# Mixing stage: rebalancing convolution and softmax scaling across engines, resizing the key-stack buffer, and reordering the four branches' phases

A Trainium2 kernel in Tile, reviewed for correctness before it was run.

## The reference

~~~python
import math
import jax
import jax.numpy as jnp
from jax import lax
import numpy as np
D_MODEL = 1024
BATCH = 1
SEQ = 256
DEPTH = 2
CTX_LEN = 256
GRID_W = 64
HEAD_DIM = 64
ROPE_BASE = 10000.0
Q_BLOCK = 128
EPS = 1e-6
N_MOD = 9
N_BRANCH = 4
BRANCH_W = D_MODEL // 2
A_Q_HEADS = BRANCH_W // HEAD_DIM
A_KV_HEADS = 2
A_GROUP = A_Q_HEADS // A_KV_HEADS
B_CH = BRANCH_W
CONV_W = 31
C_HEADS = BRANCH_W // (2 * HEAD_DIM)
C_V_DIM = 2 * HEAD_DIM
D_GROUPS = 4
D_GROUP_CH = BRANCH_W // D_GROUPS
D_FF = 256 * ((8 * D_MODEL // 3 + 255) // 256)
ATTN_SCALE = HEAD_DIM ** -0.5
IN_SIZES = (A_Q_HEADS * HEAD_DIM, A_KV_HEADS * HEAD_DIM, A_KV_HEADS * HEAD_DIM,
            2 * B_CH,
            C_HEADS * 2 * HEAD_DIM, C_HEADS * 2 * HEAD_DIM, C_HEADS * C_V_DIM,
            D_GROUPS * D_GROUP_CH,
            N_BRANCH * D_MODEL)
IN_COLS = sum(IN_SIZES)
kernel_name = 'hybrid_prefix_dit_block'
def rms_norm(x, g):
    xf = x.astype(jnp.float32)
    y = xf * lax.rsqrt(jnp.mean(xf * xf, axis=-1, keepdims=True) + EPS)
    return (y * g.astype(jnp.float32)).astype(x.dtype)
def layer_norm(x, g, b):
    xf = x.astype(jnp.float32)
    mu = jnp.mean(xf, axis=-1, keepdims=True)
    xc = xf - mu
    var = jnp.mean(xc * xc, axis=-1, keepdims=True)
    return (xc * lax.rsqrt(var + EPS) * g.astype(jnp.float32) + b.astype(jnp.float32)).astype(x.dtype)
def modulate(x, shift, scale):
    return x * (1 + scale) + shift
def adaln(cond, w, b):
    m = jax.nn.silu(cond) @ w + b
    return m.reshape(cond.shape[0], N_MOD, 1, D_MODEL)
def swiglu(x, w1, w3, w2):
    return (jax.nn.silu(x @ w1) * (x @ w3)) @ w2
def half_ffn(h, shift, scale, gate, g, w1, w3, w2):
    n = modulate(rms_norm(h, g), shift, scale)
    return h + 0.5 * gate * swiglu(n, w1, w3, w2)
def split_cols(z):
    offs, acc = [], 0
    for s in IN_SIZES[:-1]:
        acc += s
        offs.append(acc)
    return jnp.split(z, offs, axis=-1)
def axial_rope_tables(n_tokens):
    rows = n_tokens // GRID_W
    row = jnp.broadcast_to(jnp.arange(rows)[:, None], (rows, GRID_W)).reshape(-1).astype(jnp.float32)
    col = jnp.broadcast_to(jnp.arange(GRID_W)[None, :], (rows, GRID_W)).reshape(-1).astype(jnp.float32)
    half = HEAD_DIM // 2
    inv = ROPE_BASE ** (-jnp.arange(0, half, 2, dtype=jnp.float32) / half)
    ang_r = row[:, None] * inv
    ang_c = col[:, None] * inv
    ang = jnp.concatenate([ang_r, ang_r, ang_c, ang_c], axis=-1)
    return jnp.cos(ang), jnp.sin(ang)
def apply_rope(x, cos, sin):
    shape = (x.shape[1],) + (1,) * (x.ndim - 3) + (HEAD_DIM,)
    cos, sin = cos.reshape(shape), sin.reshape(shape)
    x1, x2, x3, x4 = jnp.split(x, 4, axis=-1)
    rot = jnp.concatenate([-x2, x1, -x4, x3], axis=-1)
    return (x * cos + rot * sin).astype(x.dtype)
def blockwise(fn, q, k, v):
    b, s = q.shape[:2]
    nb = s // Q_BLOCK
    qb = jnp.moveaxis(q.reshape((b, nb, Q_BLOCK) + q.shape[2:]), 1, 0)
    out = lax.map(lambda qi: fn(qi, k, v), qb)
    out = jnp.moveaxis(out, 0, 1)
    return out.reshape((b, s) + out.shape[3:])
def gqa_heads(aq, ak, av, qk_g):
    b, t = aq.shape[:2]
    q = rms_norm(aq.reshape(b, t, A_KV_HEADS, A_GROUP, HEAD_DIM), qk_g[0])
    k = rms_norm(ak.reshape(b, t, A_KV_HEADS, HEAD_DIM), qk_g[1])
    v = av.reshape(b, t, A_KV_HEADS, HEAD_DIM)
    return q, k, v
def gqa_attend(q, k, v):
    s = jnp.einsum('bqkgd,btkd->bkgqt', q, k).astype(jnp.float32) * ATTN_SCALE
    p = jax.nn.softmax(s, axis=-1).astype(v.dtype)
    return jnp.einsum('bkgqt,btkd->bqkgd', p, v)
def diff_heads(cq, ck, cv):
    b, t = cq.shape[:2]
    q = cq.reshape(b, t, C_HEADS, 2, HEAD_DIM)
    k = ck.reshape(b, t, C_HEADS, 2, HEAD_DIM)
    v = cv.reshape(b, t, C_HEADS, C_V_DIM)
    return q, k, v
def diff_attend(q, k, v, lam):
    s = jnp.einsum('bqhpd,bthpd->bhpqt', q, k).astype(jnp.float32) * ATTN_SCALE
    p = jax.nn.softmax(s, axis=-1)
    w = (p[:, :, 0] - lam * p[:, :, 1]).astype(v.dtype)
    return jnp.einsum('bhqt,bthe->bqhe', w, v)
def diff_out(o, g, lam_init):
    o = rms_norm(o, g) * (1.0 - lam_init)
    return o.reshape(o.shape[:2] + (BRANCH_W,))
def conv_module(u, conv_w, conv_b, ln_g, ln_b):
    a, g = jnp.split(u, 2, axis=-1)
    y = a * jax.nn.sigmoid(g)
    y = lax.conv_general_dilated(y, conv_w[:, None, :], window_strides=(1,),
                                 padding=[(CONV_W // 2, CONV_W // 2)],
                                 dimension_numbers=('NWC', 'WIO', 'NWC'),
                                 feature_group_count=B_CH) + conv_b
    return jax.nn.silu(layer_norm(y, ln_g, ln_b))
def fourier_mix(u):
    b, t = u.shape[:2]
    z = u.astype(jnp.float32).reshape(b, t, D_GROUPS, D_GROUP_CH)
    f = jnp.fft.fft2(z, axes=(1, 3), norm='ortho').real
    return f.reshape(b, t, BRANCH_W).astype(u.dtype)
def merge(y_a, y_b, y_c, y_d, gate_logits, w_branch, w_out):
    y = jnp.stack([y_a, y_b, y_c, y_d], axis=2)
    proj = jnp.einsum('btnc,ncd->btnd', y, w_branch)
    g = jax.nn.sigmoid(gate_logits.reshape(gate_logits.shape[:2] + (N_BRANCH, D_MODEL)))
    return jnp.einsum('btnd,btnd->btd', g, proj) @ w_out
def token_mixing(n, nc, w_in, qk_norm_a, conv_w, conv_b, conv_ln_g, conv_ln_b,
                 diff_lam, diff_subln_g, w_branch, w_out, lam_init, cos, sin, update_ctx):
    aq, ak, av, bu, cq, ck, cv, du, gl = split_cols(n @ w_in)
    aqc, akc, avc, buc, cqc, ckc, cvc, duc, glc = split_cols(nc @ w_in)
    lp = diff_lam.astype(jnp.float32)
    lam = jnp.exp(jnp.sum(lp[0] * lp[1])) - jnp.exp(jnp.sum(lp[2] * lp[3])) + lam_init
    qa, ka, va = gqa_heads(aq, ak, av, qk_norm_a)
    qa, ka = apply_rope(qa, cos, sin), apply_rope(ka, cos, sin)
    qac, kac, vac = gqa_heads(aqc, akc, avc, qk_norm_a)
    y_a = blockwise(gqa_attend, qa, jnp.concatenate([ka, kac], axis=1), jnp.concatenate([va, vac], axis=1))
    y_a = y_a.reshape(y_a.shape[:2] + (BRANCH_W,))
    qd, kd, vd = diff_heads(cq, ck, cv)
    qd, kd = apply_rope(qd, cos, sin), apply_rope(kd, cos, sin)
    qdc, kdc, vdc = diff_heads(cqc, ckc, cvc)
    y_c = blockwise(lambda qi, k, v: diff_attend(qi, k, v, lam), qd,
                    jnp.concatenate([kd, kdc], axis=1), jnp.concatenate([vd, vdc], axis=1))
    y_c = diff_out(y_c, diff_subln_g, lam_init)
    y_b = conv_module(bu, conv_w, conv_b, conv_ln_g, conv_ln_b)
    y_d = fourier_mix(du)
    y = merge(y_a, y_b, y_c, y_d, gl, w_branch, w_out)
    if not update_ctx:
        return y, None
    y_a_ctx = gqa_attend(qac, kac, vac)
    y_a_ctx = y_a_ctx.reshape(y_a_ctx.shape[:2] + (BRANCH_W,))
    y_c_ctx = diff_out(diff_attend(qdc, kdc, vdc, lam), diff_subln_g, lam_init)
    y_b_ctx = conv_module(buc, conv_w, conv_b, conv_ln_g, conv_ln_b)
    y_d_ctx = fourier_mix(duc)
    y_ctx = merge(y_a_ctx, y_b_ctx, y_c_ctx, y_d_ctx, glc, w_branch, w_out)
    return y, y_ctx
def setup_inputs(seed: int = 0) -> dict:
    key = jax.random.key(seed)
    ks = jax.random.split(key, 21)
    def nrm(k, shape, scale):
        return jax.random.normal(k, shape, jnp.float32) * scale
    return {
        'x': nrm(ks[0], (BATCH, SEQ, D_MODEL), 1.0),
        'c': nrm(ks[1], (BATCH, D_MODEL), 1.0),
        'ctx': nrm(ks[2], (BATCH, CTX_LEN, D_MODEL), 1.0),
        'c_ctx': nrm(ks[3], (D_MODEL,), 1.0),
        'ada_w': nrm(ks[4], (DEPTH, D_MODEL, N_MOD * D_MODEL), 0.5 * D_MODEL ** -0.5),
        'ada_b': nrm(ks[5], (DEPTH, N_MOD * D_MODEL), 0.01),
        'norm_g': 1.0 + nrm(ks[6], (DEPTH, 3, D_MODEL), 0.02),
        'ffn_w1': nrm(ks[7], (DEPTH, 2, D_MODEL, D_FF), D_MODEL ** -0.5),
        'ffn_w3': nrm(ks[8], (DEPTH, 2, D_MODEL, D_FF), D_MODEL ** -0.5),
        'ffn_w2': nrm(ks[9], (DEPTH, 2, D_FF, D_MODEL), D_FF ** -0.5),
        'w_in': nrm(ks[10], (DEPTH, D_MODEL, IN_COLS), D_MODEL ** -0.5),
        'qk_norm_a': 1.0 + nrm(ks[11], (DEPTH, 2, HEAD_DIM), 0.02),
        'conv_w': nrm(ks[12], (DEPTH, CONV_W, B_CH), CONV_W ** -0.5),
        'conv_b': nrm(ks[13], (DEPTH, B_CH), 0.01),
        'conv_ln_g': 1.0 + nrm(ks[14], (DEPTH, B_CH), 0.02),
        'conv_ln_b': nrm(ks[15], (DEPTH, B_CH), 0.01),
        'diff_lam': nrm(ks[16], (DEPTH, 4, HEAD_DIM), 0.1),
        'diff_subln_g': 1.0 + nrm(ks[17], (DEPTH, C_V_DIM), 0.02),
        'w_branch': nrm(ks[18], (DEPTH, N_BRANCH, BRANCH_W, D_MODEL), BRANCH_W ** -0.5),
        'w_out': nrm(ks[19], (DEPTH, D_MODEL, D_MODEL), D_MODEL ** -0.5),
        'final_g': 1.0 + nrm(ks[20], (D_MODEL,), 0.02),
    }
def reference(x, c, ctx, c_ctx, ada_w, ada_b, norm_g, ffn_w1, ffn_w3, ffn_w2, w_in, qk_norm_a,
              conv_w, conv_b, conv_ln_g, conv_ln_b, diff_lam, diff_subln_g, w_branch, w_out, final_g):
    cos, sin = axial_rope_tables(x.shape[1])
    h, hc = x, ctx
    for l in range(DEPTH):
        update_ctx = l < DEPTH - 1
        lam_init = 0.8 - 0.6 * math.exp(-0.3 * l)
        m = adaln(c, ada_w[l], ada_b[l])
        mc = adaln(c_ctx[None, :], ada_w[l], ada_b[l])
        h = half_ffn(h, m[:, 0], m[:, 1], m[:, 2], norm_g[l, 0], ffn_w1[l, 0], ffn_w3[l, 0], ffn_w2[l, 0])
        hc = half_ffn(hc, mc[:, 0], mc[:, 1], mc[:, 2], norm_g[l, 0], ffn_w1[l, 0], ffn_w3[l, 0], ffn_w2[l, 0])
        n = modulate(rms_norm(h, norm_g[l, 1]), m[:, 3], m[:, 4])
        nc = modulate(rms_norm(hc, norm_g[l, 1]), mc[:, 3], mc[:, 4])
        y, y_ctx = token_mixing(n, nc, w_in[l], qk_norm_a[l], conv_w[l], conv_b[l], conv_ln_g[l],
                                conv_ln_b[l], diff_lam[l], diff_subln_g[l], w_branch[l], w_out[l],
                                lam_init, cos, sin, update_ctx)
        h = h + m[:, 5] * y
        h = half_ffn(h, m[:, 6], m[:, 7], m[:, 8], norm_g[l, 2], ffn_w1[l, 1], ffn_w3[l, 1], ffn_w2[l, 1])
        if update_ctx:
            hc = hc + mc[:, 5] * y_ctx
            hc = half_ffn(hc, mc[:, 6], mc[:, 7], mc[:, 8], norm_g[l, 2], ffn_w1[l, 1], ffn_w3[l, 1], ffn_w2[l, 1])
    return rms_norm(h, final_g)
_drawn_inputs = setup_inputs
def setup_inputs(seed=0):
    import zlib
    import numpy as np
    out = dict(_drawn_inputs(seed))
    spreads = {}
    factors = {'ada_b': 3.831,
     'norm_g': 6.366,
     'qk_norm_a': 8.0,
     'conv_b': 30.493,
     'conv_ln_g': 31.728,
     'conv_ln_b': 60.013,
     'diff_lam': 3.535,
     'diff_subln_g': 27.154,
     'final_g': 8.793}
    for name, (base, spread) in spreads.items():
        noise = np.random.default_rng([zlib.crc32(name.encode()), seed]).standard_normal(out[name].shape)
        drawn = base * np.exp(spread * noise) if base else spread * noise
        out[name] = jnp.asarray(drawn.astype(out[name].dtype))
    for name, factor in factors.items():
        out[name] = (out[name] * factor).astype(out[name].dtype)
    return out
~~~

## The kernel before

This version passed the check below.

Parts that the change does not touch are left out, as marked.

~~~python
import math
from contextlib import ExitStack, nullcontext
import numpy as np
import concourse.bacc as bacc
import concourse.bass as bass
import concourse.tile as tile
from concourse import mybir
from concourse.bass_utils import run_bass_kernel_spmd
F32 = mybir.dt.float32
F32R = mybir.dt.float32r
AF = mybir.ActivationFunctionType
ALU = mybir.AluOpType
AX = mybir.AxisListType
E = mybir.EngineType
PSUM = bass.MemoryType.PSUM
L, D, FF = 2, 1024, 2816
DB, FB = D // 128, FF // 128
T = 256
EPS = 1e-6
A_Q, A_K, A_V, B_A, B_G, C_Q, C_K, C_V, D_U, GATE = (
    0, 512, 640, 768, 1280, 1792, 2304, 2816, 3328, 3840)
TAPS = 31
PAD = 15
LAT, CTX, ALL = slice(0, T), slice(T, 2 * T), slice(0, 2 * T)
N_CHUNKS = L * ((2 * 3 * DB * FB + DB * 62 + 16 * DB + 64) // 8 + 72)
def a_cols(j):
    return np.concatenate([np.arange(64 * j, 64 * j + 64), np.arange(256 + 64 * j, 256 + 64 * j + 64)])
SMALL = {}
# ... lines 29 to 36 left out
N_SMALL = _at + 24
CONSTS = {}
# ... lines 39 to 43 left out
N_CONST = _at
EARLY = CONSTS["cos"][0]
def constants():
# ... lines 47 to 55 left out
    ang = np.tile(np.concatenate([row, row, col, col], axis=1).T, (2, 1))
# ... lines 57 to 70 left out
def lambda_init(l):
    return 0.8 - 0.6 * math.exp(-0.3 * l)
def spread(main, *sides):
    total, at = sum(c for c, _ in main), 0.0
    done = [0] * len(sides)
# ... lines 76 to 92 left out
class Build:
    def __init__(self, nc, tc, es, d):
# ... lines 95 to 97 left out
        pool = lambda name, **kw: es.enter_context(tc.tile_pool(name=name, **kw))
# ... lines 99 to 104 left out
        self.small = f.tile([128, N_SMALL], F32, name="small")
        self.const = f.tile([128, EARLY], F32, name="const")
        self.h = f.tile([128, DB, 2 * T], F32, name="h")
        self.nh = f.tile([128, DB, 2 * T], F32R, name="nh")
        self.nl = f.tile([128, DB, 2 * T], F32R, name="nl")
        self.st = f.tile([128, DB, 32], F32, name="st")
        self.mod = [f.tile([128, 72, 2], F32, name=f"mod{l}") for l in range(L)]
        self.lam = [f.tile([128, 4], F32, name=f"lam{l}") for l in range(L)]
        self.eps = f.tile([128, 1], F32, name="eps")
        self.zero = f.tile([128, 1], F32, name="zero")
    def sm(self, *key):
        o, w = SMALL[key if len(key) > 1 else key[0]]
        return self.small[:, o:o + w]
# ... lines 118 to 120 left out
    def temp(self, name, n=512):
        return self.tmp.tile([128, n], F32, tag="t", name=name, bufs=4)
    def held(self, name, n=512):
        return self.tmp.tile([128, n], F32, tag="held", name=name, bufs=2)
    def acc(self, name):
        return self.ps.tile([128, 512], F32, tag="acc", name=name, bufs=2)
    def pair(self, name):
        return self.ps.tile([128, 512], F32, tag="pair", name=name, bufs=2)
    def aux(self, name):
        return self.ps.tile([128, 512], F32, tag="aux", name=name, bufs=4)
    def raw(self, desc, pool=None, tag="raw", bufs=3, soon=True):
        i = len(self.order)
        self.order.append(desc)
        r = (pool or self.wp).tile([128, 1024], F32, tag=tag, name=f"{tag}{i}", bufs=bufs)
# ... lines 135 to 137 left out
    def cut(self, r, low="vector", pool=None, bufs=3, into=None):
        i = len(self.order)
        with self.tc.high_priority():
            if into is None:
                hi, lo = ((pool or self.wp).tile([128, 8, 128], F32R, tag=n, name=f"{n}{i}", bufs=bufs) for n in ("hi", "lo"))
# ... lines 143 to 154 left out
    def mm3(self, out, w, x, start, stop):
# ... lines 156 to 158 left out
        mm(out, w[1], x[0], start=False, stop=stop)
    def split(self, hi, lo, src, scale=1.0):
        nc = self.nc
        nc.scalar.activation(out=hi, in_=src, func=AF.Copy, scale=scale)
# ... lines 163 to 169 left out
    def start(self, pool):
# ... lines 171 to 179 left out
        for gi, group in enumerate(groups):
# ... lines 181 to 186 left out
            raw.append(pool.tile([128, DB, 256 * n], F32, name=f"adaraw{gi}"))
# ... lines 188 to 198 left out
        for cols in (LAT, CTX):
            q = pool.tile([128, DB, T], F32, tag="q", name=f"q{cols.start}", bufs=1)
# ... lines 201 to 235 left out
        c = pool.tile([128, 2, D], F32, tag="q", name="condrow", bufs=1)
        nc.sync.dma_start(out=c, in_=d["cond"])
        nc.scalar.activation(out=c, in_=c, func=AF.Silu)
        self.cond = self.dram.tile([128, 2, D], F32, name="cond", tag="cond", bufs=1)
# ... lines 240 to 296 left out
    def rstd(self, x, n, count, name, heads=1):
# ... lines 298 to 303 left out
        r = self.tmp.tile([128, 8], F32, tag="rs", name=f"{name}_s", bufs=2)
# ... lines 305 to 307 left out
        w = self.tmp.tile([128, 512], F32, tag="rstd", name=f"{name}_w", bufs=1)
# ... lines 309 to 315 left out
    def norm_parts(self, l, which, s, r, pooled=()):
# ... lines 317 to 323 left out
        def start(b):
            t[b] = self.temp(f"nt{b}", T)
            scale, shift = mods(b)
            if b in pooled:
                nc.vector.tensor_tensor(out=t[b], in0=self.h[:, b, cols], in1=r, op=ALU.mult)
                nc.gpsimd.tensor_scalar(out=t[b], in0=t[b], scalar1=scale, scalar2=shift, op0=ALU.mult, op1=ALU.add)
            else:
                nc.vector.scalar_tensor_tensor(out=t[b], in0=self.h[:, b, cols], scalar=scale, in1=r, op0=ALU.mult,
                                               op1=ALU.mult)
        def high(b):
            if b in pooled:
                nc.scalar.activation(out=self.nh[:, b, cols], in_=t[b], func=AF.Copy)
            else:
                nc.scalar.activation(out=self.nh[:, b, cols], in_=t[b], func=AF.Identity, bias=mods(b)[1])
        def low(b):
            hi, lo = self.nh[:, b, cols], self.nl[:, b, cols]
            if b in pooled:
                nc.gpsimd.tensor_tensor(out=lo, in0=t[b], in1=hi.bitcast(F32), op=ALU.subtract)
            else:
                nc.vector.scalar_tensor_tensor(out=lo, in0=t[b], scalar=mods(b)[1], in1=hi.bitcast(F32), op0=ALU.add,
                                               op1=ALU.subtract)
        return start, high, low
# ... lines 346 to 360 left out
    def park(self, cols):
        self.parked = self.dram.tile([DB, 128, 512], F32, name="parked", tag="parked", bufs=1)
        for b in range(DB):
            self.nc.sync.dma_start(out=self.parked[b, :, cols], in_=self.h[:, b, cols])
    def project(self, l, m, b, block, n, x, w, h0=None, warm=False):
        p = self.acc(f"pr{l}{m}{b}")
        for k in range(n):
            self.mm3(p[:, 0:w], block(b, k), [t[:, 0:w] for t in x(k)], k == 0, k == n - 1)
            if k == n - 1:
                self.epilogue(l, m, b, p, slice(0, w), h0)()
                if warm:
                    t = self.tmp.tile([128, 1], F32, tag="warm", name="warm", bufs=1)
# ... lines 373 to 375 left out
    def epilogue(self, l, m, b, p, cols, h0=None):
        h = self.h[:, b]
        for s, c in enumerate((LAT, CTX)):
            if cols.start <= c.start < cols.stop:
                self.nc.vector.scalar_tensor_tensor(out=h[:, c], in0=p[:, c], scalar=self.mod[l][:, m * DB + b, s:s + 1],
                                                    in1=(h if h0 is None else h0)[:, c], op0=ALU.mult, op1=ALU.add)
        return self.square(b, cols)
    def close(self, l, m, last, block, n, x, w, h0s, closing, fill=(), fill_end=None, early=0):
        l2, which, first = closing
        two = lambda i: (self.acc, self.pair) if i < 2 else (self.aux, self.aux)
        banks = {b: [p(f"{n}{l}{m}{b}") for p, n in zip(two(i), ("pr", "prc"))] for i, b in enumerate(reversed(last))}
# ... lines 387 to 394 left out
        for b, k in todo:
            block(b, k)
        raws = [self.raw(c) for c in first]
        self.region = self.tc.manual_schedule(engines={E.PE, E.DVE, E.Activation, E.Pool})
        self.region.__enter__()
        self.first = []
        split = lambda i, low="vector": self.first.append(self.cut(raws[i], low))
        for b, k in todo:
            product(0, b, k)
            if k == n - 1:
                self.epilogue(l, m, b, banks[b][0], LAT, h0s.get(b))()
                if w == T:
                    split(len(self.first), "gpsimd")
        beside = [lambda a=a: product(1, *a) for a in todo] if w > T else list(fill)
        for f in beside[:4]:
# ... lines 410 to 413 left out
        if w == T:
            split(2, "gpsimd")
        elif not early:
            split(0, "gpsimd")
        r = turn()
        for f in beside[8:]:
# ... lines 420 to 436 left out
        if not early:
            split(1)
        split(2, "gpsimd")
        self.after = self.context(l2, which)
    def context(self, l, which):
# ... lines 442 to 446 left out
    def halves(self, banks, widths):
        alone = not self.after
        for part in (LAT, CTX):
            todo = [(i, k) for i, n in enumerate(widths) if n >= part.stop for k in range(DB)]
            for i, k in sorted(todo, key=lambda x: x[1]) if alone else todo:
                self.mm3(banks[i][:, part], self.first[i][k], self.n(k, part), k == 0, k == DB - 1)
                if part is LAT and (i, k) in ((0, 7), (1, 2)) and self.after:
                    self.after.pop(0)()
# ... lines 455 to 458 left out
    def ffn(self, l, j, streams, rounds, closing):
# ... lines 460 to 462 left out
        with self.tc.tile_pool(name=f"ffn{l}{j}", bufs=1) as pool:
            gh = pool.tile([128, FB, w], F32R, name="gh")
            gl = pool.tile([128, FB, w], F32R, name="gl")
            spare = lambda i, name, dt: pool.tile([128, 2, D], dt, tag=f"spare{i}", name=name, bufs=1)
# ... lines 467 to 473 left out
            def column(name, i, key, bank):
                if key in early:
                    return early[key]
                wk = self.column(name, (l, j), np.arange(128 * i, 128 * i + 128))
                p = bank(key)
                for k in range(DB):
                    self.mm3(p[:, cols], wk[k], self.n(k, cols), k == 0, k == DB - 1)
                return p
            def up(i):
# ... lines 483 to 502 left out
            main += [s for b in range(last) for s in stepped(down(b), (8, 8, 6))]
            spread(main[:8])
            if l == j == 0:
                self.lambdas()
            spread(main[8:-3], self.ada_rows(*rounds, spare(0, "cond", F32), spare(1, "prods", F32)) if rounds else ())
            spread(main[-3:])
            if closing:
                self.close(l, m, (DB - 2, DB - 1), block, FB, lambda k: (gh[:, k], gl[:, k]), w, {}, closing, early=4)
    def lambdas(self):
# ... lines 512 to 517 left out
        for l, lam in enumerate(self.lam):
            init = lambda_init(l)
            nc.vector.tensor_reduce(out=lam[:, 0:2], in_=pv[:, 2 * l:2 * l + 2], axis=AX.X, op=ALU.add)
            nc.scalar.activation(out=lam[:, 0:2], in_=lam[:, 0:2], func=AF.Exp)
            nc.vector.tensor_tensor(out=lam[:, 2:3], in0=lam[:, 1:2], in1=lam[:, 0:1], op=ALU.subtract)
            nc.vector.tensor_scalar(out=lam[:, 2:3], in0=lam[:, 2:3], scalar1=-init, scalar2=None, op0=ALU.add)
            nc.vector.tensor_scalar(out=lam[:, 3:4], in0=self.sm("sub_g", l), scalar1=1.0 - init, scalar2=None,
                                    op0=ALU.mult)
    def mixing_first(self, l):
        return [self.columns("w_in", (l,), np.arange(c, c + 128)) for c in (A_K, A_V, B_G)]
    def mixing(self, l, closing):
        nc = self.nc
        S = 2 if l == 0 else 1
# ... lines 531 to 533 left out
        with self.tc.tile_pool(name=f"mix{l}", bufs=2) as mp:
            tl = lambda tag, name, bufs, shape=(128, 512), dt=F32: mp.tile(list(shape), dt, tag=tag, name=name,
                                                                            bufs=bufs)
            early = {"ak": self.pair("ak"), "av": self.pair("av"), "bg0": self.acc("bg0")}
            self.late = mp.tile([128, N_CONST - EARLY], F32, name="late", bufs=1)
# ... lines 539 to 543 left out
            def y_tiles(br, i):
                if (br, i) not in y:
                    y[br, i] = (tl("yh", f"yh{br}{i}", 8, (128, w), F32R), tl("yl", f"yl{br}{i}", 8, (128, w), F32R))
                return y[br, i]
            def win(base, n, name, columns=None):
                if name in early:
                    return early[name]
                wk = self.column("w_in", (l,), np.arange(base, base + 128) if columns is None else columns)
                p = self.acc(name)
                for k in range(DB):
                    self.mm3(p[:, 0:n], wk[k], self.n(k, slice(0, n)), k == 0, k == DB - 1)
                return p
            cw = tl("cw", "cw", 1, (128, 4, TAPS))
            nc.vector.tensor_scalar(out=cw, in0=self.sm("conv_w", l).rearrange("p (i k) -> p i k", k=TAPS),
                                    scalar1=0.5, scalar2=None, op0=ALU.mult)
            conv_out = [tl(f"cv{i}", f"cv{i}", 1, (128, S, T)) for i in range(4)]
            pads, half = {}, {}
            def b_gate(i):
                p = win(B_G + 128 * i, w, f"bg{i}")
                half[i] = self.temp(f"bth{i}")
                nc.scalar.activation(out=half[i][:, 0:w], in_=p[:, 0:w], func=AF.Tanh, scale=0.5)
            def b_value(i):
                p = win(B_A + 128 * i, w, f"ba{i}")
                yp = tl("yp", f"yp{i}", 2, (128, S, T + 2 * PAD))
                nc.gpsimd.memset(yp[:, :, 0:PAD], 0.0)
                nc.gpsimd.memset(yp[:, :, PAD + T:], 0.0)
                nc.vector.scalar_tensor_tensor(out=yp[:, :, PAD:PAD + T],
                                               in0=half[i][:, 0:w].rearrange("p (s t) -> p s t", t=T), scalar=1.0,
                                               in1=p[:, 0:w].rearrange("p (s t) -> p s t", t=T),
                                               op0=ALU.add, op1=ALU.mult)
                pads[i] = yp
            def taps(i, k0, k1):
                o, yp = conv_out[i], pads[i]
                for k in range(k0, k1):
                    x, wk = yp[:, :, k:k + T], cw[:, i, k:k + 1]
                    if k == 0:
                        (nc.gpsimd if i == 1 else nc.vector).tensor_scalar(out=o, in0=x, scalar1=wk, scalar2=self.sm("conv_b", l)[:, i:i + 1],
                                                op0=ALU.mult, op1=ALU.add)
                    elif i == 1:
                        q = tl("tap", f"tap{k}", 1, (128, S, T))
                        nc.gpsimd.tensor_scalar(out=q, in0=x, scalar1=wk, scalar2=self.zero, op0=ALU.mult,
                                                op1=ALU.add)
                        nc.gpsimd.tensor_tensor(out=o, in0=o, in1=q, op=ALU.add)
                    else:
                        nc.vector.scalar_tensor_tensor(out=o, in0=x, scalar=wk, in1=o, op0=ALU.mult, op1=ALU.add)
            cn = {}
            def conv_mean():
                o = [t.rearrange("p s t -> p (s t)") for t in conv_out]
                s = self.temp("cs")
                nc.vector.tensor_tensor(out=s[:, 0:w], in0=o[0], in1=o[1], op=ALU.add)
                for i in (2, 3):
                    nc.vector.tensor_tensor(out=s[:, 0:w], in0=s[:, 0:w], in1=o[i], op=ALU.add)
                ps = self.aux("cmean")
                nc.tensor.matmul(ps[:, 0:w], self.cst("ones"), s[:, 0:w], start=True, stop=True)
                s2 = self.held("cs2")
                for i in range(4):
                    nc.vector.scalar_tensor_tensor(out=o[i], in0=ps[:, 0:w], scalar=-1.0 / 512, in1=o[i],
                                                   op0=ALU.mult, op1=ALU.add)
                    if i == 0:
                        nc.scalar.activation(out=s2[:, 0:w], in_=o[i], func=AF.Square)
                    else:
                        q = self.temp(f"csq{i}")
                        nc.scalar.activation(out=q[:, 0:w], in_=o[i], func=AF.Square)
                        nc.vector.tensor_tensor(out=s2[:, 0:w], in0=s2[:, 0:w], in1=q[:, 0:w], op=ALU.add)
                cn["s2"] = s2
            def conv_rstd():
                cn["r"] = self.rstd(cn["s2"][:, 0:w], w, 512, f"cln{l}")
            def conv_turn():
                cn["r"] = cn["r"]()
            def conv_norm(i):
                o = conv_out[i].rearrange("p s t -> p (s t)")
                nc.vector.tensor_tensor(out=o, in0=o, in1=cn["r"], op=ALU.mult)
                nc.gpsimd.tensor_scalar(out=o, in0=o, scalar1=self.sm("ln_g", l)[:, i:i + 1],
                                        scalar2=self.sm("ln_b", l)[:, i:i + 1], op0=ALU.mult, op1=ALU.add)
                t = self.temp(f"cth{i}")
                nc.scalar.activation(out=t[:, 0:w], in_=o, func=AF.Tanh, scale=0.5)
                nc.vector.scalar_tensor_tensor(out=o, in0=t[:, 0:w], scalar=1.0, in1=o, op0=ALU.add, op1=ALU.mult)
                yh, yl = y_tiles(1, i)
                self.split(yh, yl, o, 0.5)
            fsd, fab = {}, {}
            def f_columns(g):
                p = win(D_U + 128 * g, w, f"du{g}")
                u = self.temp(f"u{g}")
                nc.scalar.activation(out=u[:, 0:w], in_=p[:, 0:w], func=AF.Copy)
                uv = u[:, 0:w].rearrange("p (s e t) -> p s e t", e=2, t=128)
                sd = tl("e", f"sd{g}", 4, (128, S, 2, 128))
                nc.vector.tensor_tensor(out=sd[:, :, 0], in0=uv[:, :, 0], in1=uv[:, :, 1], op=ALU.add)
                nc.vector.tensor_tensor(out=sd[:, :, 1], in0=uv[:, :, 0], in1=uv[:, :, 1], op=ALU.subtract)
                fsd[g] = sd
            def f_channels(g):
                for s in range(S):
                    q = self.aux(f"fa{g}{s}")
                    for e in range(2):
                        nc.tensor.matmul(q[:, 256 * e:256 * e + 256], fsd[g][:, s, e], self.cst("chan"), start=True,
                                         stop=True)
                    a = tl("pt", f"ab{g}{s}", 4, (128, 2, 2, 128))
                    nc.scalar.activation(out=a.rearrange("p e c f -> p (e c f)"), in_=q, func=AF.Copy)
                    fab[g, s] = a
            def f_tokens(g):
                o = self.aux(f"fo{g}")
                for s in range(S):
                    for e, (cn_, sn_) in enumerate((("ce", "se"), ("co", "so"))):
                        v = o[:, 256 * s + 128 * e:256 * s + 128 * e + 128]
                        nc.tensor.matmul(v, fab[g, s][:, e, 0], self.cst(cn_), start=True, stop=False)
                        nc.tensor.matmul(v, fab[g, s][:, e, 1], self.cst(sn_), start=False, stop=True)
                yh, yl = y_tiles(3, g)
                src = o[:, 0:w].rearrange("p (s e r) -> p s r e", s=S, e=2)
                form = lambda a: a.rearrange("p (s r e) -> p s r e", s=S, e=2)
                self.split(form(yh), form(yl), src)
            def rope(t):
                rot = self.temp("rot", T)
                nc.vector.stream_shuffle(out=rot, in_=t[:, LAT], mask=[(i + 16) % 32 for i in range(32)])
                nc.vector.tensor_tensor(out=t[:, LAT], in0=t[:, LAT], in1=self.cst("cos"), op=ALU.mult)
                nc.vector.tensor_tensor(out=rot, in0=rot, in1=self.cst("sin"), op=ALU.mult)
                nc.vector.tensor_tensor(out=t[:, LAT], in0=t[:, LAT], in1=rot, op=ALU.add)
            HALF = ((slice(0, 64), slice(64, 128)), (slice(64, 128), slice(0, 64)))
            def stack_q(t, n, name):
                out = []
                for a, (own, other) in enumerate(HALF):
                    sq = tl("sq", f"{name}{a}", 4, (128, w), F32R)
                    nc.scalar.activation(out=sq[own, 0:n], in_=t[own, 0:n], func=AF.Copy)
                    nc.vector.tensor_tensor(out=sq[other, 0:n], in0=t[own, 0:n], in1=sq[own, 0:n].bitcast(F32),
                                            op=ALU.subtract)
                    out.append(sq)
                return out
            def stack_k(t, name):
                out = []
                for a, (own, other) in enumerate(HALF):
                    kh = tl("kk", f"{name}h{a}", 6, (128, 512), F32R)
                    kl = tl("kk", f"{name}l{a}", 6, (128, 512), F32R)
                    for dst in (own, other):
                        nc.scalar.activation(out=kh[dst], in_=t[own], func=AF.Copy)
                    nc.vector.tensor_tensor(out=kl[own], in0=t[own], in1=kh[own].bitcast(F32), op=ALU.subtract)
                    nc.vector.tensor_copy(out=kl[other], in_=kl[own].bitcast(F32))
                    out.append((kh, kl))
                return out
            def qk_normed(p, n, g, name):
                t, s = self.held(f"{name}t"), self.temp(f"{name}s")
                nc.scalar.activation(out=t[:, 0:n], in_=p[:, 0:n], func=AF.Copy)
                nc.scalar.activation(out=s[:, 0:n], in_=p[:, 0:n], func=AF.Square)
                turn = self.rstd(s[:, 0:n], n, 64, name, 2)
                def finish():
                    nc.vector.scalar_tensor_tensor(out=t[:, 0:n], in0=t[:, 0:n], scalar=g, in1=turn(), op0=ALU.mult,
                                                   op1=ALU.mult)
                    rope(t)
                    return t
                return finish
            def scores(sq, kt, qt, name):
                keys = ALL if qt < 2 else CTX
                nk = keys.stop - keys.start
                qs = slice(128 * qt, 128 * qt + 128)
                p = self.aux(f"s{name}")
                nc.tensor.matmul(p[:, 0:nk], sq[:, qs], kt[0][:, keys], start=True, stop=False)
                nc.tensor.matmul(p[:, 0:nk], sq[:, qs], kt[1][:, keys], start=False, stop=True)
                st = tl("stat", f"st{name}", 4, (128, 2))
                nc.vector.tensor_reduce(out=st[:, 0:1], in_=p[:, 0:nk], axis=AX.X, op=ALU.max, negate=True)
                e = tl("e", f"e{name}", 4)
                nc.scalar.activation(out=e[:, 0:nk], in_=p[:, 0:nk], func=AF.Exp, bias=st[:, 0:1],
                                     accum_out=st[:, 1:2])
                nc.vector.reciprocal(out=st[:, 1:2], in_=st[:, 1:2])
                return e, st, nk
            def scaled(e, nk, by):
                nc.vector.tensor_scalar(out=e[:, 0:nk], in0=e[:, 0:nk], scalar1=by, scalar2=None, op0=ALU.mult)
            def turned(e, nk, name):
                p = self.aux(f"tp{name}")
                for k in range(nk // 128):
                    nc.tensor.transpose(p[:, 128 * k:128 * k + 128], e[:, 128 * k:128 * k + 128], self.cst("ident"))
                t = tl("pt", f"pt{name}", 4)
                nc.scalar.activation(out=t[:, 0:nk], in_=p[:, 0:nk], func=AF.Copy)
                return t
            va = tl("va", "va", 1, (128, 4, 128))
            qg = tl("qg", "qg", 1, (128, 1))
            nc.vector.tensor_scalar(out=qg, in0=self.sm("qk_g", l)[:, 0:1], scalar1=0.125, scalar2=None, op0=ALU.mult)
            ak, aq, ae, at = [], {}, {}, {}
            def a_k():
                turn = qk_normed(win(A_K, 512, "ak"), 512, self.sm("qk_g", l)[:, 1:2], f"ak{l}")
                return lambda: ak.extend(stack_k(turn(), "ak"))
            def a_v():
                p = win(A_V, 512, "av")
                t = self.temp("avt")
                nc.scalar.activation(out=t, in_=p, func=AF.Copy)
                tp = self.aux("avp")
                for k in range(4):
                    nc.tensor.transpose(tp[:, 128 * k:128 * k + 128], t[:, 128 * k:128 * k + 128], self.cst("ident"))
                nc.scalar.activation(out=va.rearrange("p a b -> p (a b)"), in_=tp, func=AF.Copy)
            def a_q(j):
                aq[j] = qk_normed(win(None, w, f"aq{j}", a_cols(j)), w, qg, f"aq{l}{j}")
            def a_q_turn(j):
                aq[j] = stack_q(aq[j](), w, f"aq{j}")
            def a_scores(j, qt):
                for a in range(2):
                    e, st, nk = scores(aq[j][a], ak[a], qt, f"a{j}{qt}{a}")
                    scaled(e, nk, st[:, 1:2])
                    ae[j, qt, a] = e, nk
            def a_turn(j, qt):
                at[j, qt] = [turned(*ae[j, qt, a], f"a{j}{qt}{a}") for a in range(2)]
            def a_values(j, qt):
# ... lines 741 to 748 left out
                self.split(yh[:, qs], yl[:, qs], o[:, 0:128])
            vc = tl("vc", "vc", 1, (128, 4, 512))
            lam = self.lam[l]
            cvp, cq, ck, ce, ct, co, cr = [], {}, {}, {}, {}, {}, {}
            def c_v(k2):
# ... lines 754 to 764 left out
                if k2 == DB - 2:
                    for t in range(4):
                        nc.scalar.activation(out=vc[:, t], in_=cvp[t], func=AF.Copy)
            def c_q(h):
                p = win(C_Q + 128 * h, w, f"cq{h}")
                t = self.held(f"cqt{h}")
                nc.scalar.activation(out=t[:, 0:w], in_=p[:, 0:w], func=AF.Copy, scale=0.125)
                rope(t)
                cq[h] = stack_q(t, w, f"cq{h}")
            def c_k(h):
                p = win(C_K + 128 * h, 512, f"ck{h}")
                t = self.held(f"ckt{h}")
                nc.scalar.activation(out=t, in_=p, func=AF.Copy)
                rope(t)
                ck[h] = stack_k(t, f"ck{h}")
            def c_scores(h, qt):
                e0, s0, nk = scores(cq[h][0], ck[h][0], qt, f"c{h}{qt}0")
                e1, s1, nk = scores(cq[h][1], ck[h][1], qt, f"c{h}{qt}1")
                nc.vector.tensor_tensor(out=s1[:, 1:2], in0=s1[:, 1:2], in1=lam[:, 2:3], op=ALU.mult)
                scaled(e1, nk, s1[:, 1:2])
                nc.vector.scalar_tensor_tensor(out=e0[:, 0:nk], in0=e0[:, 0:nk], scalar=s0[:, 1:2], in1=e1[:, 0:nk],
                                               op0=ALU.mult, op1=ALU.add)
                ce[h, qt] = e0, nk
            def c_turn(h, qt):
                ct[h, qt] = turned(*ce[h, qt], f"c{h}{qt}")
            def c_values(h, qt):
# ... lines 791 to 796 left out
                for k in range(n):
                    nc.tensor.matmul(o[:, 0:128], vc[:, k0 + k, 128 * h:128 * h + 128],
                                     ct[h, qt][:, 128 * k:128 * k + 128], start=k == 0, stop=k == n - 1)
                nc.scalar.activation(out=oc[:, 128 * qt:128 * qt + 128], in_=o[:, 0:128], func=AF.Copy)
            def c_norm(h, qt):
                if qt == 2 * S - 1:
# ... lines 803 to 812 left out
            def gate(br, m):
                p = win(GATE + br * D + 128 * m, w, f"g{br}{m}")
                gates[br, m] = tl("gate", f"gt{br}{m}", 3, (128, w))
                nc.scalar.activation(out=gates[br, m], in_=p[:, 0:w], func=AF.Tanh, scale=0.5)
            def branch(br, m2, first):
                rows = (lambda k: a_cols(k)) if br == 0 else (lambda k: np.arange(128 * k, 128 * k + 128))
                ch = self.chunk([("w_branch", (l, br), rows(k), np.arange(128 * m, 128 * m + 128))
                                 for m in (m2, m2 + 1) for k in range(4)])
                for m in (m2, m2 + 1):
                    p = self.pair(f"b{br}{m}")
                    for k in range(4):
                        self.mm3(p[:, 0:w], ch[(m - m2) * 4 + k], y[br, k], k == 0, k == 3)
                    t = z[m] if first else self.temp(f"bt{br}{m}", w)
                    nc.vector.scalar_tensor_tensor(out=t, in0=gates[br, m], scalar=1.0, in1=p[:, 0:w], op0=ALU.add,
                                                   op1=ALU.mult)
                    if not first:
                        nc.gpsimd.tensor_tensor(out=z[m], in0=t, in1=z[m], op=ALU.add)
            def finish(ms):
                for m in ms:
                    self.split(self.nh[:, m, cols], self.nl[:, m, cols], z[m], 0.5)
            def merge(br, first=False, last=False):
                out = [(8, lambda m=m: gate(br, m)) for m in range(3)]
                for m2 in range(0, DB, 2):
                    out.append((8, lambda m2=m2: branch(br, m2, first)))
                    out += [(8, lambda m=m: gate(br, m)) for m in (m2 + 3, m2 + 4) if m < DB]
                    if last and m2 >= 4:
# ... lines 839 to 846 left out
            def fetch(b):
                h0[b] = tl("pt", f"h0{b}", 4)
                nc.sync.dma_start(out=h0[b][:, cols], in_=self.parked[b, :, cols])
            mixed = lambda k: (self.nh[:, k], self.nl[:, k])
# ... lines 851 to 860 left out
                    for d, f in stages:
                        if 0 <= i - d < n:
                            side.append(lambda f=f, a=pairs[i - d]: f(*a))
                return side
            per = 2 * S
            side_a = lagged([(0, a_scores), (1, a_turn), (2, a_values)],
                            {per * j - d: [lambda f=f, j=j: f(j)] for j in range(1, 4) for d, f in ((2, a_q), (1, a_q_turn))})
            side_c = lagged([(0, c_scores), (1, c_turn), (3, c_out), (2, c_values), (2, c_norm)],
                            {per * h - 1: [lambda h=h: c_q(h), lambda h=h: c_k(h)] for h in range(1, 4)})
            conv = [lambda i=i, k=k: taps(i, k, min(k + 3, TAPS)) for i in range(4) for k in range(0, TAPS, 3)]
            nconv = len(conv) // 4
            conv_tail = [conv_mean, conv_rstd, conv_turn] + [lambda i=i: conv_norm(i) for i in range(4)]
            turn = a_k()
            a_v()
            b_gate(0)
            b_value(0)
            turn()
            for k in range(0, DB, 2):
                c_v(k)
            a_q(0)
            b_gate(1)
            a_q_turn(0)
            b_value(1)
            def four(g):
                return [(8, lambda: f_columns(g)), (8, lambda: f_columns(g + 1)), (8 * S, lambda: f_channels(g)),
                        (4 * S, lambda: f_tokens(g)), (8 * S, lambda: f_channels(g + 1)),
                        (4 * S, lambda: f_tokens(g + 1))]
            spread([(8, lambda: c_q(0)), (8, lambda: c_k(0)), (8, lambda: b_gate(2)), (8, lambda: b_value(2))]
                   + four(0), side_a, conv[:2 * nconv])
            spread(merge(0, first=True) + [(8, lambda: b_gate(3)), (8, lambda: b_value(3))] + four(2) + merge(3),
                   side_c, conv[2 * nconv:3 * nconv], [lambda: None] * (3 * nconv) + conv[3 * nconv:])
            spread(merge(2), conv_tail)
            spread(merge(1, last=True) + [(8, lambda b=b: out_proj(b)) for b in range(last[0])])
            fill, fill_end = self.ada(1, 8, mp) if l == 1 else ((), None)
            for f in fill[:1]:
                f()
            for b in last:
                fetch(b)
            self.close(l, 5, last, block, DB, mixed, w, h0, closing, fill[1:], fill_end)
    def run(self):
        nc = self.nc
        self.region = self.tc.manual_schedule(engines={E.PE, E.DVE, E.Activation, E.Pool, E.SP})
        self.region.__enter__()
        with self.tc.tile_pool(name="first", bufs=1) as pool:
            self.start(pool)
        self.region.__exit__(None, None, None)
        self.ffn(0, 0, (0, 1), (0, range(2, 9)), (0, 1, self.mixing_first(0)))
        self.mixing(0, (0, 2, self.ffn_first(0, 1)))
        self.ffn(0, 1, (0, 1), (1, range(4)), (1, 0, self.ffn_first(1, 0)))
        self.ffn(1, 0, (0, 1), (1, range(4, 8)), (1, 1, self.mixing_first(1)))
        self.mixing(1, (1, 2, self.ffn_first(1, 1)))
        self.ffn(1, 1, (0,), (), None)
        gain = self.sm("final_g")
        pooled = (0, 1)
        for b in pooled:
            h = self.h[:, b, LAT]
            nc.gpsimd.tensor_scalar(out=h, in0=h, scalar1=gain[:, b:b + 1], scalar2=self.zero, op0=ALU.mult, op1=ALU.add)
        turn = self.rstd(self.ssum[:, LAT], T, D, "final")
        r = turn()
        copy = self.temp("final_r", T)
        nc.scalar.activation(out=copy, in_=turn(self.aux("final2")), func=AF.Copy)
        for b in range(DB):
            h = self.h[:, b, LAT]
            if b in pooled:
                nc.gpsimd.tensor_tensor(out=h, in0=h, in1=copy, op=ALU.mult)
            else:
                nc.vector.scalar_tensor_tensor(out=h, in0=h, scalar=gain[:, b:b + 1], in1=r, op0=ALU.mult,
# ... lines 928 to 930 left out
def small_params(a):
# ... lines 932 to 936 left out
    for l in range(L):
        put(("ada_b", l), fm(a["ada_b"][l]))
        put(("norm_g", l), fm(a["norm_g"][l].reshape(-1)))
        put(("conv_w", l), a["conv_w"][l].reshape(TAPS, 4, 128).transpose(2, 1, 0).reshape(128, -1))
        put(("conv_b", l), fm(a["conv_b"][l]))
        put(("ln_g", l), fm(a["conv_ln_g"][l]))
        put(("ln_b", l), fm(a["conv_ln_b"][l]))
# ... lines 944 to 948 left out
def kernel(**inputs):
# ... lines 950 to 959 left out
    d = {n: nc.dram_tensor(n, v.shape, F32, kind="ExternalInput").ap() for n, v in arrays.items()}
    d["wst"] = nc.dram_tensor("wst", (N_CHUNKS, 128, 1024), F32, kind="ExternalInput").ap()
    d["out"] = nc.dram_tensor("out", (128, 8, T), F32, kind="ExternalOutput").ap()
# ... lines 963 to 982 left out
~~~

## The change

The change evens out engine load in the token-mixing stage. All convolution taps become fused VectorE instructions, so GpSimd loses its two-instruction path and the `tap` scratch tile. The softmax scaling moves to ScalarE, and the freed scratch space pays for a seventh `kk` slot. The phases are also reordered: the Fourier branch is computed and merged first beside branch A's attention, branch C's query and key projections come just before their use, and the last convolution channel shares the third phase with the normalisation tail.

~~~diff
--- before.py
+++ after.py
@@ -576,15 +576,10 @@
                 o, yp = conv_out[i], pads[i]
                 for k in range(k0, k1):
                     x, wk = yp[:, :, k:k + T], cw[:, i, k:k + 1]
                     if k == 0:
-                        (nc.gpsimd if i == 1 else nc.vector).tensor_scalar(out=o, in0=x, scalar1=wk, scalar2=self.sm("conv_b", l)[:, i:i + 1],
+                        nc.vector.tensor_scalar(out=o, in0=x, scalar1=wk, scalar2=self.sm("conv_b", l)[:, i:i + 1],
                                                 op0=ALU.mult, op1=ALU.add)
-                    elif i == 1:
-                        q = tl("tap", f"tap{k}", 1, (128, S, T))
-                        nc.gpsimd.tensor_scalar(out=q, in0=x, scalar1=wk, scalar2=self.zero, op0=ALU.mult,
-                                                op1=ALU.add)
-                        nc.gpsimd.tensor_tensor(out=o, in0=o, in1=q, op=ALU.add)
                     else:
                         nc.vector.scalar_tensor_tensor(out=o, in0=x, scalar=wk, in1=o, op0=ALU.mult, op1=ALU.add)
             cn = {}
             def conv_mean():
@@ -668,10 +663,10 @@
                 return out
             def stack_k(t, name):
                 out = []
                 for a, (own, other) in enumerate(HALF):
-                    kh = tl("kk", f"{name}h{a}", 6, (128, 512), F32R)
-                    kl = tl("kk", f"{name}l{a}", 6, (128, 512), F32R)
+                    kh = tl("kk", f"{name}h{a}", 7, (128, 512), F32R)
+                    kl = tl("kk", f"{name}l{a}", 7, (128, 512), F32R)
                     for dst in (own, other):
                         nc.scalar.activation(out=kh[dst], in_=t[own], func=AF.Copy)
                     nc.vector.tensor_tensor(out=kl[own], in0=t[own], in1=kh[own].bitcast(F32), op=ALU.subtract)
                     nc.vector.tensor_copy(out=kl[other], in_=kl[own].bitcast(F32))
@@ -702,9 +697,9 @@
                                      accum_out=st[:, 1:2])
                 nc.vector.reciprocal(out=st[:, 1:2], in_=st[:, 1:2])
                 return e, st, nk
             def scaled(e, nk, by):
-                nc.vector.tensor_scalar(out=e[:, 0:nk], in0=e[:, 0:nk], scalar1=by, scalar2=None, op0=ALU.mult)
+                nc.scalar.activation(out=e[:, 0:nk], in_=e[:, 0:nk], func=AF.Copy, scale=by)
             def turned(e, nk, name):
                 p = self.aux(f"tp{name}")
                 for k in range(nk // 128):
                     nc.tensor.transpose(p[:, 128 * k:128 * k + 128], e[:, 128 * k:128 * k + 128], self.cst("ident"))
@@ -881,16 +876,18 @@
             b_gate(1)
             a_q_turn(0)
             b_value(1)
             def four(g):
-                return [(8, lambda: f_columns(g)), (8, lambda: f_columns(g + 1)), (8 * S, lambda: f_channels(g)),
-                        (4 * S, lambda: f_tokens(g)), (8 * S, lambda: f_channels(g + 1)),
-                        (4 * S, lambda: f_tokens(g + 1))]
-            spread([(8, lambda: c_q(0)), (8, lambda: c_k(0)), (8, lambda: b_gate(2)), (8, lambda: b_value(2))]
-                   + four(0), side_a, conv[:2 * nconv])
-            spread(merge(0, first=True) + [(8, lambda: b_gate(3)), (8, lambda: b_value(3))] + four(2) + merge(3),
-                   side_c, conv[2 * nconv:3 * nconv], [lambda: None] * (3 * nconv) + conv[3 * nconv:])
-            spread(merge(2), conv_tail)
+                return [(8, lambda: f_columns(g)), (8, lambda: f_columns(g + 1)), (3, lambda: f_channels(g)),
+                        (3, lambda: f_tokens(g)), (3, lambda: f_channels(g + 1)), (3, lambda: f_tokens(g + 1))]
+            def b_block(i):
+                return [(8, lambda: b_gate(i)), (8, lambda: b_value(i))]
+            first = merge(3, first=True)
+            at1, at2 = 2 * nconv + 2, 3 * nconv
+            spread(four(0) + four(2) + first[:6] + b_block(2) + first[6:] + [(8, lambda: c_q(0)), (8, lambda: c_k(0))],
+                   side_a, conv[:at1])
+            spread(b_block(3) + merge(0), side_c, conv[at1:at2])
+            spread(merge(2), conv[at2:] + conv_tail)
             spread(merge(1, last=True) + [(8, lambda b=b: out_proj(b)) for b in range(last[0])])
             fill, fill_end = self.ada(1, 8, mp) if l == 1 else ((), None)
             for f in fill[:1]:
                 f()
~~~

## The check

The check is the build for the chip, then a run in the instruction-level simulator with its race detector on. The run must end, and the outputs must be finite and agree with the reference within bounds. The ways it can end:

A. it passes
B. a data race: two accesses to the same memory (SBUF, PSUM or DRAM) that nothing orders, a PSUM bank conflict among them
C. a semaphore race: a wait that different increments can meet, or an increment or clear that is not ordered with a wait and can change what the wait sees
D. deadlock or hang: instructions wait on each other for ever, whether the build finds the cycle, the simulator stops, or the run times out
E. NaN or inf turns up in an output or on the way
F. wrong values: finite, but they differ from the reference by more than the check allows
G. a read of memory that was never written or still holds another tile's data, or an access out of bounds
H. the build refuses the kernel: no space, an operand or instruction that the hardware rules do not allow, or a check of the builder such as low-precision accumulation
I. the chip stops the program with an error

## The review, before the run

**Python order of the phases.** For l=0 the first `spread` costs 28+28+96+16+16 = 184. `nconv` is 11, so `conv[:at1]` holds 24 steps: channels 0 and 1, plus two steps of channel 2.
- Those two steps come due only after cost 168. `b_block(2)` ends at 120, so `pads[2]` exists.
- Channel 3's taps run in the third phase, after `b_block(3)` in the second.
- `first[:6]` holds the first `branch(3, …)`, emitted after `four(0)+four(2)` have filled all four `y[3,k]`.
- `merge(0)` follows all of `side_a`, `merge(2)` follows `side_c`, and `merge(1)` follows `conv_tail`. `z[m]` is still written first by the `first=True` merge, now branch 3.

**`yp`, 2 slots.** `yp2` needs `yp0` back. By cost 120 about 16 conv steps are out, and channel 0 needs 11. `yp3` needs `yp1`, whose taps all fall in the first phase. Safe.

**`yh`/`yl`, 8 slots each.** The first phase makes y3 and y0, exactly 8. y2 takes y3's slots after `merge(3)`, and y1 takes y0's after `merge(0)`. Safe.

**`gate`, 3 slots.** The order is three gates, a branch freeing two, then two more gates. Inserting `b_block(2)` between pairs changes nothing.

**`sq`, 4 slots, and `kk`, 7 slots.** `c_q(0)` and `c_k(0)` now come after roughly 50 of the 54 side steps, past the last `a_scores`. aq2, aq3 and ak can therefore drain without waiting on later work. Later, ck0 (4) plus three tiles of ck1 fill `kk`. The fourth waits only for `c_scores(0,3)`, which needs nothing from ck1.

**`e`, `pt` and `aux`, 4 slots each.** This is the main deadlock suspect.
- Worst `e` case: `sd0`, `sd1` and two tiles of the previous score pair are live, so both new `aux` score banks are held. Either `f_channels(0)` frees `sd0` or the two transposes frees the old `e` tiles. A transpose releases `e` before its copy needs a `pt` slot, so the score banks drain.
- `ab` is two `pt` tiles per group for l=0. When `pt` is full, `f_tokens` or `a_values` must find an `aux` bank. With two transpose banks held and the scores drained, one is free.
- The old order left `ab` live across about nine side steps. The new cost of 3 leaves about one, so pressure falls.

**Moved instructions.** `scaled` runs in place on ScalarE and reads `e` and `st` after Exp and `reciprocal`. These are ordinary tile accesses that Tile orders across engines. Channel 1 now uses the same vector code as the other three channels, initialised by the k == 0 instruction. The arithmetic is equivalent up to rounding, and the order of the z sum is immaterial.

**Builder rules.** `func=AF.Copy, scale=by` passes a [128,1] scale. The Trainium skill's ScalarE page allows per-partition pointer scales, and no bias pointer is used with Copy. An extra assertion in the builder cannot be ruled out.

**Space.** For l=0, dropping `tap` saves 2×256×4 = 2048 bytes per partition and the extra `kk` slot costs 512×4 = 2048, net zero. For l=1, `tap` was only 1024 bytes, so the pool grows by 1 KiB. There, `yh`, `yl`, `cv`, `sq` and `gate` halve, saving far more. The unseen `self.ada(1, 8, mp)` tiles use space there too.

**Weights.** The number of `column`/`chunk` calls is unchanged. The first three (ak, av, bg0) still match `mixing_first`.

**PSUM.** The acc, pair and aux tags still total 8 banks. Accumulation groups are unchanged.

The least trusted place is the `e`/`pt`/`aux` interplay in the first `spread`, then the pointer scale on Copy and the l=1 space.

A 77%, B 2%, C 1%, D 8%, E 1%, F 3%, G 2%, H 6%, I 0%

Forecast: A.

## The result

The version deadlocked.

~~~text
DeadlockException: Deadlock detected!
Tile adaraw511_17496 (needed by I-17497, InstDMACopy from kernel.py::136) is waiting for a slot of tag 'adaraw' of pool 'mix1' (bufs=7); all of that tag's slots are held by adaraw504_17477, adaraw505_17479, adaraw506_17481, adaraw507_17483, adaraw508_17485, adaraw509_17487, adaraw510_17489.
Tile ab30_14219 (needed by I-14220, InstActivation from kernel.py::635) is waiting for a slot of tag 'pt' of pool 'mix1' (bufs=4); all of that tag's slots are held by pta000_14072, pta001_14079, pta010_14207, pta011_14214.
Tile gt33_14521 (needed by I-14522, InstActivation from kernel.py::811) is waiting for a slot of tag 'gate' of pool 'mix1' (bufs=3); all of that tag's slots are held by gt30_14277, gt31_14327, gt32_14381.
Tile bg2_14600 (needed by I-14601, InstMatmult from kernel.py::157) is waiting for a slot of tag 'acc' of pool 'ps' (bufs=2); all of that tag's slots are held by g33_14496, g34_14550.
Tile hi447_14715 (needed by I-14717, InstActivation from kernel.py::146) is waiting for a slot of tag 'hi' of pool 'wp' (bufs=3); all of that tag's slots are held by hi441_14413, hi445_14596, hi446_14659.
Tile raw449_14879 (needed by I-14880, InstDMACopy from kernel.py::136) is waiting for a slot of tag 'raw' of pool 'wp' (bufs=3); all of that tag's slots are held by raw446_14713, raw447_14764, raw448_14829.
If the tiles on a line above must be live at the same time, raise bufs= for their tag or give some of them another tag.
  line 960, in kernel: with tile.TileContext(nc) as tc, ExitStack() as es:
~~~

## The repair

A later version passed the same check. Against the failing version:

~~~diff
--- before.py
+++ after.py
@@ -658,20 +658,20 @@
                     sq = tl("sq", f"{name}{a}", 4, (128, w), F32R)
                     nc.scalar.activation(out=sq[own, 0:n], in_=t[own, 0:n], func=AF.Copy)
                     nc.vector.tensor_tensor(out=sq[other, 0:n], in0=t[own, 0:n], in1=sq[own, 0:n].bitcast(F32),
                                             op=ALU.subtract)
                     out.append(sq)
                 return out
             def stack_k(t, name):
                 out = []
                 for a, (own, other) in enumerate(HALF):
-                    kh = tl("kk", f"{name}h{a}", 7, (128, 512), F32R)
-                    kl = tl("kk", f"{name}l{a}", 7, (128, 512), F32R)
+                    kh = tl("kk", f"{name}h{a}", 6, (128, 512), F32R)
+                    kl = tl("kk", f"{name}l{a}", 6, (128, 512), F32R)
                     for dst in (own, other):
                         nc.scalar.activation(out=kh[dst], in_=t[own], func=AF.Copy)
                     nc.vector.tensor_tensor(out=kl[own], in0=t[own], in1=kh[own].bitcast(F32), op=ALU.subtract)
                     nc.vector.tensor_copy(out=kl[other], in_=kl[own].bitcast(F32))
                     out.append((kh, kl))
                 return out
             def qk_normed(p, n, g, name):
                 t, s = self.held(f"{name}t"), self.temp(f"{name}s")
                 nc.scalar.activation(out=t[:, 0:n], in_=p[:, 0:n], func=AF.Copy)
@@ -852,44 +852,49 @@
                 side = []
                 lag = max(d for d, _ in stages)
                 for i in range(n + lag):
                     side += extra.get(i, [])
                     for d, f in stages:
                         if 0 <= i - d < n:
                             side.append(lambda f=f, a=pairs[i - d]: f(*a))
                 return side
             per = 2 * S
-            side_a = lagged([(0, a_scores), (1, a_turn), (2, a_values)],
+            side_a = lagged([(2, a_values), (1, a_turn), (0, a_scores)],
                             {per * j - d: [lambda f=f, j=j: f(j)] for j in range(1, 4) for d, f in ((2, a_q), (1, a_q_turn))})
-            side_c = lagged([(0, c_scores), (1, c_turn), (3, c_out), (2, c_values), (2, c_norm)],
+            side_c = lagged([(3, c_out), (2, c_values), (2, c_norm), (1, c_turn), (0, c_scores)],
                             {per * h - 1: [lambda h=h: c_q(h), lambda h=h: c_k(h)] for h in range(1, 4)})
             conv = [lambda i=i, k=k: taps(i, k, min(k + 3, TAPS)) for i in range(4) for k in range(0, TAPS, 3)]
             nconv = len(conv) // 4
             conv_tail = [conv_mean, conv_rstd, conv_turn] + [lambda i=i: conv_norm(i) for i in range(4)]
             turn = a_k()
             a_v()
             b_gate(0)
             b_value(0)
             turn()
             for k in range(0, DB, 2):
                 c_v(k)
             a_q(0)
             b_gate(1)
             a_q_turn(0)
             b_value(1)
-            def four(g):
-                return [(8, lambda: f_columns(g)), (8, lambda: f_columns(g + 1)), (3, lambda: f_channels(g)),
-                        (3, lambda: f_tokens(g)), (3, lambda: f_channels(g + 1)), (3, lambda: f_tokens(g + 1))]
+            def four(g, between):
+                def step():
+                    f_channels(g)
+                    between()
+                    f_tokens(g)
+                return (8 + 4 * S, step)
             def b_block(i):
                 return [(8, lambda: b_gate(i)), (8, lambda: b_value(i))]
-            first = merge(3, first=True)
+            gates_first = merge(3, first=True)
+            fourier = [(8, lambda: f_columns(0))] + [four(g, lambda g=g: f_columns(g + 1)) for g in range(3)]
+            fourier.append(four(3, gates_first.pop(0)[1]))
             at1, at2 = 2 * nconv + 2, 3 * nconv
-            spread(four(0) + four(2) + first[:6] + b_block(2) + first[6:] + [(8, lambda: c_q(0)), (8, lambda: c_k(0))],
+            spread(fourier + gates_first[:6] + b_block(2) + gates_first[6:] + [(8, lambda: c_q(0)), (8, lambda: c_k(0))],
                    side_a, conv[:at1])
             spread(b_block(3) + merge(0), side_c, conv[at1:at2])
             spread(merge(2), conv[at2:] + conv_tail)
             spread(merge(1, last=True) + [(8, lambda b=b: out_proj(b)) for b in range(last[0])])
             fill, fill_end = self.ada(1, 8, mp) if l == 1 else ((), None)
             for f in fill[:1]:
                 f()
             for b in last:
                 fetch(b)
~~~

## Which parts matter

Each of these was run through the same check:

- only the part of the repair at lines 667 to 668 (from `kh = tl("kk", f"{name}h{a}", 7, (128, 512), F32R)`) of the failing version: deadlocked, as before
- only the part of the repair at lines 861 to 863 (from `side_a = lagged([(0, a_scores), (1, a_turn), (2, a_values)],`) of the failing version: passed the check
- only the part of the repair at lines 879 to 886 (from `def four(g):`) of the failing version: deadlocked ("DeadlockException: Deadlock detected! / Tile ab10_3823 (needed by I-3824, InstActivation from kernel.py::635) is waiting for a slot of tag 'pt' of pool 'mix0' (bufs=4); all of that tag's slots are held by pta000_3727, pta001_3734, pta010_3805, pta011_3812. / Tile gt33_4466 (needed by I-4467, InstActivation from kernel.py::811) is waiting for a slot of tag 'gate' of pool 'mix0' (bufs=3); all of that tag's slots are held by gt30_4112, gt31_4263, gt32_4328.")

## Why

**The fault is the order in which the first `spread` of `mixing(1)` emits its steps.** It gives a fifth `pt` tile a consumer, `f_tokens(3)`, that stands ahead of the step that would free a `pt` slot.

**Counting for l = 1.** S = 1, `per` = 2, and `side_a` has 30 steps (24 stage calls, 6 extras). The main list costs 184. The body of `spread` is left out of the listing. The count below assumes that after each main step it emits `floor(len * at / total)` side steps in all.

- `side_a` steps 6 to 9 (i = 2) are `a_q(2)`, `a_scores(1,0)`, `a_turn(0,1)`, `a_values(0,0)`.
- After `f_tokens(2)` the cost is 50: 30·50/184 = 8.15, so step 8, `a_turn(0,1)`, is out.
- After `f_channels(3)` the cost is 53: 8.64, so nothing new.
- After `f_tokens(3)` the cost is 56: 9.13, so `a_values(0,0)` comes only now.

Code order is therefore `pta000`, `pta001`, `pta010`, `pta011`, `ab30`, then `f_tokens(3)`, then `a_values(0,0)`; `ab20`, written between the two pairs, is already released by `f_tokens(2)`, which stands before `pta010`. The tile numbers agree: `pta011_14214` is followed at once by `ab30_14219`.

**The cycle.**
- `ab30` needs one of four `pt` slots, all held by earlier tiles. `pta000` and `pta001` are freed by `a_values(0,0)`, which is later in the code.
- `f_tokens(3)` allocates `o = self.aux(f"fo{g}")`. Its first write is a matmul that reads `fab[g, s]`, which is `ab30`.
- `a_values(0,0)` also needs a PSUM tile `o`. If it is an `aux` tile, as the similar steps suggest, it must be first written after `fo3`, because tiles of one tag are first written in code order.

So `ab30` waits for `a_values(0,0)`, which waits behind `fo3`, which waits for `ab30`. No `aux` line appears in the message: `fo3` lacks data, not a slot. Strict code order on the engines is not the explanation, since `gt30` to `gt32`, `g33` and `g34` got slots although they come after `ab30`.

**The other lines are mostly downstream.** `gt33` waits for `gt30` or `gt31`, which `branch(3, 0)` frees only after reading `y[3, 3]` from `f_tokens(3)`. `acc` fills behind it, since `g33` is evacuated into `gt33`. The `hi`, `raw` and `adaraw` lines look like weight prefetch that is full.

**Why mix0 got through.** There `side_a` has 54 steps. `a_turn(0,1)` is out at cost 22 (6.46). `f_channels(1)` follows, and `a_values(0,0)` comes at cost 25 (7.34), before `f_tokens(1)`.

**What made it appear.** `f_channels` used to cost `8 * S`. By the same count, 30·8/72 (the old total for l = 1) let about three side steps in between channels and tokens. The new cost of 3, in a total that the reordering raised to 184, lets in about half a step.

**Repair.** Lines 861 to 863 alone pass. Putting `a_values` before `a_turn` in each trip frees the older pair before the newer one asks. At most two `pta` tiles then meet S `ab` tiles, which is at most 4. That is a cure by order, not a silenced check.

The `kk` change from 7 to 6 alone deadlocks as before, and lines 861 to 863 alone pass with 7, so it is unrelated. The `four` rewrite alone also deadlocks: in mix0 `ab10` waits behind four `pta` tiles of the same names. There the same rule gives 54·24/192 = 6.75, six steps, before `four(1)`.

**Not settled.** The passing part changes `side_a` and `side_c` together. By the count only `side_a` matters in this phase; a run with it alone is not run. The body of `a_values`, that of `spread` and the list `pairs` that `lagged` walks are inferred.

## On a chip

The builder finds the cycle while it assigns slots, so no program exists to run on a chip. This rests on the `DeadlockException` raised from `with tile.TileContext(nc) as tc`; nothing shown tests this order on hardware.

## The review in hindsight

The review named the right place, "the `e`/`pt`/`aux` interplay in the first `spread`", and gave D only 8%.

The step that failed is: "When `pt` is full, `f_tokens` or `a_values` must find an `aux` bank. With two transpose banks held and the scores drained, one is free." It assumed that a free bank is enough. But `f_tokens` cannot run at all while its own `ab` tile has no slot, and `a_values`, later in the code, cannot take an `aux` slot ahead of `fo3`, if its `o` is an `aux` tile as inferred above. The question was the order within the tag, not the number of free banks.

The second error is "The new cost of 3 leaves about one, so pressure falls." The side steps between `f_channels` and `f_tokens` were what let `a_values` in. Shortening the gap removed the escape.

The phase walk was also done "For l=0". For l = 1 the cost stays 184 but `side_a` has 30 steps, not 54, so the two lists interleave differently. Listing the first nine `side_a` steps for S = 1 against costs 47, 50, 53 and 56, under the natural rounding, puts four `pta` tiles before `ab30` and `f_tokens(3)` before `a_values(0,0)`. Even without the rounding rule, `lagged` emitting `a_turn` before `a_values` showed that two pairs, all four `pt` slots, are live in code order.

## What to carry to other kernels

When steps that share a slot tag are interleaved, list their writes and last reads in code order for every parameter value, since a different step count changes the interleaving. A free slot does not help a tile if an earlier tile of the same tag still waits for data: check for a cycle that runs through two tags. In a lagged pipeline, emit the stage that frees a tile before the stage that allocates the next one; here that order alone cleared the deadlock.
